# A change to a kernel

A Trainium2 kernel in Tile. Each change is traced through the code before it is run; then its result is given, and at the end why.

## The inputs

From the reference program:

~~~python
D_MODEL = 2048
BATCH = 1
SEQ = 256
DEPTH = 1
SSM_WIDTH = D_MODEL // 2
SSM_GROUP = 16
SSM_GROUPS = SSM_WIDTH // SSM_GROUP
SSM_STATE = 64
ATTN_WIDTH = D_MODEL - SSM_WIDTH
HEAD_DIM = 128
N_HEADS = ATTN_WIDTH // HEAD_DIM
DILATED_BRANCHES = ((128, 1), (512, 4), (2048, 16))
FFN_HIDDEN = ((8 * D_MODEL + 3 * 256 - 1) // (3 * 256)) * 256
IN_PROJ_WIDTH = SSM_WIDTH + 3 * ATTN_WIDTH
N_MOD = 6
DT_MIN = 1e-3
DT_MAX = 1e-1
NORM_EPS = 1e-6
MASK_VALUE = -1e30
CHUNK = 64
N_META = 16
D_MIX = D_MODEL
D_POOL = D_MIX // 2
POOL_WINDOWS = (2, 4, 8, 16)
N_POOL_GROUPS = len(POOL_WINDOWS)
POOL_GROUP = D_POOL // N_POOL_GROUPS
D_ATT = D_MIX - D_POOL
N_HEADS_2 = D_ATT // HEAD_DIM
D_IN = D_POOL + 3 * D_ATT + N_HEADS_2
D_FF = ((8 * D_MODEL // 3 + 255) // 256) * 256
Q_BLOCK = 128
EPS = 1e-6
_drawn_inputs = setup_inputs
def setup_inputs(seed=0):
    out = dict(first_inputs(seed))
    for name, value in second_inputs(seed + 1).items():
        if name != "x":
            out[name + "_2"] = value
    return out
def setup_inputs(seed=0):
    import zlib
    import numpy as np
    out = dict(_drawn_inputs(seed))
    spreads = {}
    factors = {'norm1_w': 8.0,
     'ssm_a_re': 64.0,
     'ssm_a_im': 64.0,
     'ssm_log_dt': 64.0,
     'ssm_b_re': 64.0,
     'ssm_b_im': 64.0,
     'ssm_c_re': 64.0,
     'ssm_c_im': 64.0,
     'q_norm_w': 8.0,
     'k_norm_w': 8.0,
     'norm2_w': 8.0,
     'ffn1_norm_2': 11.368,
     'q_norm_2': 128.667,
     'k_norm_2': 101.287,
     'ffn2_norm_2': 10.932,
     'mix_norm_2': 4.001,
     'b_forget_2': 33.024,
     'pool_scale_2': 8.0}
    for name, (base, spread) in spreads.items():
        noise = np.random.default_rng([zlib.crc32(name.encode()), seed]).standard_normal(out[name].shape)
        drawn = base * np.exp(spread * noise) if base else spread * noise
        out[name] = __import__('jax').numpy.asarray(drawn.astype(out[name].dtype))
    for name, factor in factors.items():
        out[name] = (out[name] * factor).astype(out[name].dtype)
    return out
~~~

## The kernel

This version passes the check below. Parts that the changes do not touch are left out, as marked.

~~~python
import math
from contextlib import ExitStack
import numpy as np
import concourse.bass as bass
import concourse.tile as tile
from concourse import mybir
F32 = mybir.dt.float32
F32R = mybir.dt.float32r
I32 = mybir.dt.int32
AF = mybir.ActivationFunctionType
ALU = mybir.AluOpType
AX = mybir.AxisListType
PSUM = bass.MemoryType.PSUM
P = 128
D = 2048
NK = D // P
S = 256
NM = 16
L = S + NM
FH = 5632
HEADS = 8
PAIRS = 32
# ... lines 23 to 31 left out
def const_table():
# ... lines 33 to 35 left out
    for col, t0, ns in ((0, 0, 128), (128, 128, 256)):
# ... lines 37 to 40 left out
        c[:, C_CNT + col:C_CNT + col + ns] = cnt
        c[:, C_DIST + col:C_DIST + col + ns] = np.where(cnt > 0, d, 1e32)
    c[:, C_MASK:C_MASK + 144] = np.where(np.arange(144)[None, :] <= t + NM, 0.0, -1e30)
    c[:, C_MASK + 144:C_MASK + 416] = np.where(np.arange(272)[None, :] <= t + NM + 128, 0.0, -1e30)
# ... lines 45 to 59 left out
class Net:
    def __init__(self, tc, a):
        self.tc, self.nc, self.a = tc, tc.nc, a
        self.items = []
        self.kt = 2
# ... lines 65 to 67 left out
        self.late, self.normed, self.adas, self.rank, self.evac = [], {}, {}, 0, 30
    def pool(self, name, bufs=1, psum=False, side=None):
        kw = dict(name=name, bufs=bufs)
        if psum:
            kw["space"] = PSUM
        if side:
            kw["side"] = side
        cm = self.tc.tile_pool(reuse_waits="tile", **kw)
        p = cm.__enter__()
        self.open[name] = cm
        return p
    def close(self, name):
        self.open.pop(name).__exit__(None, None, None)
    def do(self, fn):
        self.items.append((None, fn))
    def weight(self, src, *fns, raw=False):
        box = {}
        for i, fn in enumerate(fns):
            self.items.append(((src, raw, i, len(fns), box), fn))
    def collect(self, fn):
        old, self.items = self.items, []
        fn()
        new, self.items = self.items, old
        return new
    @staticmethod
    def weave(main, extra, a=0.0, b=1.0):
        n, m, out, j = len(main), len(extra), [], 0
        for i, it in enumerate(main):
            out.append(it)
            while j < m and (i + 1) / n >= a + (b - a) * (j + 1) / (m + 1):
                out.append(extra[j])
                j += 1
        return out + extra[j:]
    def fetch(self, src, raw, i, parts, box):
        _, x, y = src.shape
        if i == 0:
            if x * y > 1024 or self.half is None:
                t = self.rawp.tile([P, 2048], F32, tag="raw", name="raw")
# ... lines 106 to 111 left out
    def part(self, src, raw, i, parts, box):
        _, x, y = src.shape
        n = x // parts
        r = box["r"][:, i * n:(i + 1) * n]
        if raw:
            return r
        hl = self.hlp.tile([P, 2, 1024], F32R, tag="hl", name="hl")[:, :, :n * y].rearrange("p t (x y) -> p t x y", x=n)
        self.split(hl, r)
        return hl
    def look(self):
        spec = self.spec
        while self.near < len(spec) and (spec[self.near][1] or self.out <= 2) and self.near < self.holds[0]:
            while self.far < len(spec) and self.far <= self.near + 3:
                self.fetch(*spec[self.far])
                self.far += 1
            self.got[self.near] = self.part(*spec[self.near])
            self.out += not spec[self.near][1]
            self.near += 1
    def run(self):
        self.spec = [it[0] for it in self.items if it[0] not in (None, HOLD)]
        self.got, self.near, self.far, self.out, self.holds, at = {}, 0, 0, 0, [], 0
        for sp, fn in self.items:
            if sp == HOLD:
                self.holds.append(at + 1)
            at += sp not in (None, HOLD)
        self.holds.append(1 << 30)
        at = 0
        for sp, fn in self.items:
            if sp in (None, HOLD):
                if sp:
                    self.holds.pop(0)
                fn()
                continue
            self.look()
            self.out -= not sp[1]
# ... lines 147 to 153 stand in the diff
    def urgent(self, n, fn):
        def f(*args):
            if not n:
                return fn(*args)
            old, self.rank = self.rank, n
            with self.tc.high_priority(offset=n):
                fn(*args)
            self.rank = old
        return f
    def defer(self, n, fn):
        self.pending.append([n - 0.01, self.urgent(self.rank, fn)])
        return self.pending[-1]
    def force(self, task):
        for i, q in enumerate(self.pending):
            if q is task:
                self.pending.pop(i)[1]()
                return
    def flush(self):
        while self.pending:
            self.pending.pop(0)[1]()
# ... lines 174 to 178 left out
    def chunk(self, w, r0, c0, k0, k1, kk, xs, cols, done, st=None, stat="w", nc_=512):
        ka, kn = (0, kk) if isinstance(kk, int) else kk
        st = {} if st is None else st
        per = 512 // cols if cols <= 256 else 1
        nb = nc_ // P
        def bank(i):
            if i not in st:
                st[i] = self.psg.tile([P, 512], F32, tag="g", name="g")
            return st[i]
        def step(k, n):
            def fn(hl):
                if stat == "w":
                    for b in range(nb):
                        ps = bank(b // per)
                        o = ps[:, (b % per) * cols:(b % per + 1) * cols]
                        for i in range(n):
                            x = xs(k + i)
                            c = slice(b * P, (b + 1) * P)
                            self.mm3(o, hl[:, 0, i, c], hl[:, 1, i, c], x[:, 0], x[:, 1],
                                     k + i == ka and b % per == 0, k + i == kn - 1 and b % per == per - 1)
                        if k + n == kn and b % per == per - 1:
                            self.urgent(self.evac, done)(b // per, ps)
                else:
                    for t in range(2):
                        ps = bank(t)
                        c = slice(t * P, (t + 1) * P)
                        for i in range(n):
                            x = xs(k + i)
                            self.mm3(ps, x[:, 0, c], x[:, 1, c], hl[:, 0, i], hl[:, 1, i], k + i == ka, k + i == kn - 1)
                        if k + n == kn:
                            self.urgent(self.evac, done)(t, ps)
            return fn
        k = k0
        while k < k1:
            n = min(self.kt, k1 - k)
            src = w[r0 + k * P:r0 + (k + n) * P, c0:c0 + nc_].rearrange("(k p) n -> p k n", p=P)
            self.weight(src, *[step(k + i, min(2, n - i)) for i in range(0, n, 2)])
            k += n
        return st
    def split(self, hl, x):
        self.nc.scalar.activation(hl[:, 0], x, AF.Copy)
        self.nc.vector.tensor_tensor(hl[:, 1], x, hl[:, 0].bitcast(F32), op=ALU.subtract)
# ... lines 221 to 254 left out
    def setup(self):
# ... lines 256 to 261 left out
        self.adp = self.pool("ada")
        cst = self.cp.tile([P, C_N], F32, name="cst")
        crow = self.cp.tile([NK, P], F32, name="crow")
# ... lines 265 to 274 left out
        for t, x in ((self.ones, 1.0), (self.onesd, 1.0 / D), (self.onesh, 1.0 / P), (self.eps, EPS),
# ... lines 276 to 278 left out
        self.psa = self.pool("psa", 4, psum=True)
# ... lines 280 to 282 left out
        self.qkt = up.tile([P, 16, S], F32, name="qk1")
        self.x1 = self.pool("x1")
        self.hp = self.pool("res", side="right")
        self.h = self.hp.tile([P, NK, L], F32, name="h")
        self.sp = self.pool("ssm", side="right")
        tp = self.tp = self.pool("start", side="right")
        self.xt = []
        for t in range(2):
            x = tp.tile([P, D], F32, name=f"xt{t}")
            nc.sync.dma_start(x, a["x"][0, t * P:(t + 1) * P, :])
            self.xt.append(x)
        pc = self.psa.tile([P, 512], F32, tag="a", name="ps_c")
        nc.tensor.transpose(pc[:, :NK], crow, self.id[:NK, :NK])
        self.cs = self.vp.tile([P, 16, 63], F32, name="cs")
        nc.gpsimd.memset(self.cs, 0.0)
        s.activation(self.cs[:, :, 31], pc[:, :NK], AF.Silu)
        nc.scalar.dma_start(cst[:, P:], a["cst"][:, P:])
        self.xin = [None] * NK
        rows = tp.tile([P, P], F32, name="rows")
        nc.gpsimd.memset(rows, 0.0)
        at, col = 0, {}
        for n in ("norm1_w", "norm2_w", "ffn1_norm_2", "mix_norm_2", "ffn2_norm_2", "pool_scale_2", "ssm_d",
                  "q_norm_w", "k_norm_w", "q_norm_2", "k_norm_2"):
            x = a[n]
            x = x.rearrange("o (k p) -> (o k) p", p=P) if len(x.shape) == 2 else \
                x.rearrange("o (k b) c -> (o k) (b c)", b=8)
            m = x.shape[0]
            nc.scalar.dma_start(rows[at:at + m, :], x)
            col[n] = (at, at + m)
            at += m
        brow = tp.tile([96, P], F32, name="brow")
        nc.scalar.dma_start(brow, a["b_ada"].rearrange("o (k p) -> (o k) p", p=P))
        self.rows, self.brow, self.col = rows, brow, col
    def vectors(self):
        nc, v = self.nc, self.nc.vector
        rows, brow, col = self.rows, self.brow, self.col
# ... lines 319 to 323 left out
        V = lambda n: vec[:, col[n][0]:col[n][1]]
# ... lines 325 to 329 left out
        for i, (n, f) in enumerate((("q_norm_w", -0.5 * QS), ("k_norm_w", -0.5), ("q_norm_2", -0.5 * QS),
# ... lines 331 to 335 left out
    def x_norm(self, t):
        nc, tp = self.nc, self.tp
        s, v = nc.scalar, nc.vector
        if t == 0:
            self.rx = self.x1.tile([P, S], F32, name="rx")
        j = tp.tile([P, D], F32, tag="xj", name="xj")
        ss = tp.tile([P, 1], F32, tag="ss", bufs=2, name="ss")
        s.activation(j, self.xt[t], AF.Square, accum_out=ss)
        v.tensor_scalar(ss, ss, 1.0 / D, None, op0=ALU.mult)
        r = self.rsqrt(tp, ss, 1, EPS, f"x{t}")
        dg = tp.tile([P, P], F32, tag="dg", bufs=2, name="dg")
# ... lines 347 to 350 left out
    def x_turn(self, i):
        nc = self.nc
        ps = self.psa.tile([P, 512], F32, tag="a", name="ps_x")
        if i == 8:
            m = self.tp.tile([P, D], F32, tag="xj", name="meta")[:NM]
            nc.scalar.dma_start(m, self.a["meta_tokens_2"])
            self.meta = m
        elif i == 9:
            for k in range(NK):
                nc.tensor.transpose(ps[:, k * NM:(k + 1) * NM], self.meta[:, k * P:(k + 1) * P], self.id[:NM, :NM])
            nc.scalar.copy(self.h[:, :, :NM], ps[:, :NK * NM].rearrange("p (k t) -> p k t", k=NK))
            self.close("start")
        else:
# ... lines 364 to 366 left out
            nc.scalar.copy(self.h[:, k:k + 4, NM + t * P:NM + (t + 1) * P], ps.rearrange("p (a b) -> p a b", a=4))
    def ada_wide(self, c0, w=512):
        nc = self.nc
        st = {}
        n = 512 * self.kt // w
        def step(k):
            def fn(raw):
                for i in range(n):
                    r = raw[:, i, :]
                    if k + i == 0:
                        st["a"] = self.adp.tile([P, w], F32, tag="adw", bufs=1, name="ada_acc")
                        nc.vector.tensor_scalar(st["a"], r, self.cs[:, 0, 31:32], None, op0=ALU.mult)
                    else:
                        nc.vector.scalar_tensor_tensor(st["a"], r, self.cs[:, k + i, 31:32], st["a"], op0=ALU.mult,
                                                       op1=ALU.add)
                if k + n == NK:
                    self.defer(1, col)
            return fn
        def col():
            pc = self.psa.tile([P, 512], F32, tag="a", name="ps_adc")
            m, b = c0 // P, w // P
            for i in range(b):
                nc.tensor.matmul(pc[:, i:i + 1], st["a"][:, i * P:(i + 1) * P], self.ones[:, 0:1], start=True, stop=True)
            self.have |= set(range(m, m + b))
            nc.vector.tensor_tensor(self.mod[:, m:m + b], pc[:, 0:b], self.bada[:, m:m + b], op=ALU.add)
        wa = self.a["w_ada"][0]
        for k in range(0, NK, n):
            self.weight(wa[k * P:(k + n) * P, c0:c0 + w].rearrange("(k p) n -> p k n", p=P), step(k), raw=True)
    def ada_part(self, *c0, n=256):
        nc = self.nc
        st = {}
        R, B = len(c0), n // P
        m0, dm = c0[0] // P, (c0[-1] - c0[0]) // P // max(R - 1, 1)
        def step(r, k):
            def fn(raw):
                if r == k == 0:
                    st["a"] = self.psa.tile([P, 512], F32, tag="a", name="ps_ada")
                for j in range(4):
# ... lines 405 to 413 stand in the diff
            for b in range(B):
                nc.tensor.matmul(pc[:, b * R:(b + 1) * R], sb[:, b * P:(b + 1) * P], self.cst[:, C_SEL:C_SEL + R], start=True,
                                 stop=True)
            v = lambda t: t[:, m0:m0 + 16 * R].rearrange("p (r b) -> p r b", r=R)[:, :, :B] if dm == 16 else \
                t[:, m0:m0 + B * R].rearrange("p (r b) -> p r b", r=R)
            assert R == 1 or dm == 16 or dm == B
            for c in c0:
                self.have |= set(range(c // P, c // P + B))
            nc.vector.tensor_tensor(v(self.mod), pc[:, :B * R].rearrange("p (b r) -> p r b", r=R), v(self.bada), op=ALU.add)
        w = self.a["w_ada"][0]
        for r, c in enumerate(c0):
            for k in range(0, NK, 4):
                src = w[k * P:(k + 4) * P, c:c + n].rearrange("(k p) n -> p k n", p=P)
                self.weight(src, step(r, k), raw=True)
    def ssm_setup(self):
        nc, a = self.nc, self.a
        v, s = nc.vector, nc.scalar
        sp = self.sp
        tp = self.tp0
        raw = tp.tile([32, 3, P], F32, name="s_raw")
# ... lines 434 to 443 left out
        are, aim, ldt = prm[:, 0:32], prm[:, 32:64], prm[:, 64:96]
# ... lines 445 to 466 left out
        bre, bim = sp.tile([P, 32], F32, name="s_abr"), sp.tile([P, 32], F32, name="s_abi")
        mul(bre, mag, cs)
        mul(bim, mag, sn)
        self.r2 = sp.tile([P, 32], F32, name="s_r2")
# ... lines 471 to 489 left out
        self.fa = sp.tile([P, PAIRS, 8], F32, name="s_fa")
        self.fb = sp.tile([P, PAIRS, 16], F32, name="s_fb")
# ... lines 492 to 498 left out
    def ssm_load(self, nm):
        nc, a = self.nc, self.a
        if nm == "b_re":
            self.tp0 = self.pool("ssm0", side="right")
            self.comp, self.sw = {}, {}
        tp = self.tp0
        w = tp.tile([32, 2048], F32, tag="s_w", bufs=1, name="s_w")
        if nm[0] == "b":
            nc.scalar.dma_start(w, a["ssm_" + nm][0].rearrange("(i g) n c -> i (g n c)", g=2))
            wv = w.rearrange("p (m c) -> p c m", c=16)
        else:
            for g in range(2):
                nc.scalar.dma_start(w.rearrange("p (c g n) -> p c g n", g=2, c=16)[:, :, g],
                                    a["ssm_" + nm][0].rearrange("(i g) c n -> i g c n", g=2)[:, g])
            wv = w.rearrange("p (c m) -> p c m", c=16)
        self.sw[nm] = wv
    def ssm_turn(self, nm):
        nc, a, tp, comp, s = self.nc, self.a, self.tp0, self.comp, self.nc.scalar
        wv = self.sw.pop(nm)
        if True:
# ... lines 519 to 521 left out
            comp[nm] = tp.tile([P, 16, PAIRS], F32, name="s_" + nm)
            s.copy(comp[nm].rearrange("p a b -> p (a b)"), ps)
    def ssm_bc(self):
        sp, tp, v, comp = self.sp, self.tp0, self.nc.vector, self.comp
        bre, bim, zr, zi = self.bcz
        mul = lambda o, x, y: v.tensor_tensor(o, x, y, op=ALU.mult)
        B = self.B = sp.tile([P, 2, 2, 16, PAIRS], F32, name="s_B")
        C = self.C = sp.tile([P, 4, 16, PAIRS], F32, name="s_C")
# ... lines 530 to 543 left out
        cmul(B[:, 0, 1], B[:, 1, 1], zr, zi, comp["b_re"], comp["b_im"])
        cmul(B[:, 0, 0], B[:, 1, 0], bre, bim, B[:, 0, 1], B[:, 1, 1])
        cmul(C[:, 0], C[:, 1], bre, bim, comp["c_re"], comp["c_im"], neg=True)
        v.tensor_copy(C[:, 2], comp["c_re"])
        v.tensor_scalar(C[:, 3], comp["c_im"], -1.0, None, op0=ALU.mult)
        self.close("ssm0")
    def ssm_buffers(self):
        nc = self.nc
        sp = self.sj = self.pool("ssmj", side="right")
        self.hst = [sp.tile([P, 4, P + 1], F32, name=f"s_h{i}") for i in range(2)]
        for t in self.hst:
            nc.gpsimd.memset(t[:, :, 0:1], 0.0)
        self.zb = sp.tile([P, 2, 4, 2, 2, 16], F32, name="s_zb")
        self.zc = [sp.tile([P, 4, 4, 2, 16], F32, name=f"s_zc{i}") for i in range(2)]
        self.d0 = sp.tile([P, 4, P], F32, name="s_d0")
        self.us = sp.tile([P, 4, P], F32, name="s_us")
        for t in [self.zb, self.d0, self.us] + self.zc:
            nc.gpsimd.memset(t, 0.0)
    def ssm(self, j):
# ... lines 563 to 565 left out
        T = lambda n, sh, bufs=1: self.sj.tile(sh, F32, tag="j_" + n, bufs=bufs, name="j_" + n)
# ... lines 567 to 577 left out
        def s0():
            zb, zc = self.zb, self.zc[j % 2]
            for g in range(2):
                h = slice(64 * g, 64 * g + 64)
                for ri in range(2):
                    s.copy(zb[h, ri, :, :, g, :], self.B[h, ri, :, :, pr].rearrange("p l c i -> p i l c"))
                s.copy(zc[h, :, :, g, :], self.C[h, :, :, pr].rearrange("p x c i -> p x i c"))
# ... lines 585 to 593 left out
        def s1():
# ... lines 595 to 608 left out
            Z["k0"] = T("k0", [P, 4, 32], 2)
            v.tensor_tensor(Z["k0"], pk[:, None, :32].to_broadcast([P, 4, 32]),
                            self.cst[:, C_BM:C_BM + P].rearrange("p (i c) -> p i c", i=4), op=ALU.mult)
        def s2():
            W, us = Z["W"], self.us
            s.copy(self.d0[:, :, 1:], self.r2[:, pr, None].to_broadcast([P, 4, P - 1]))
            Sx = Z["S"] = []
            for ri in range(2):
# ... lines 617 to 620 left out
                Sx.append(ps.rearrange("p (i k) -> p i k", i=4))
# ... lines 622 to 626 left out
        def s3():
            t1, t2, t3 = Z["t"]
            Sx, sn, cs = Z["S"], Z["sn"], Z["cs"]
# ... lines 630 to 647 left out
        def s6():
            zc = self.zc[j % 2]
            py = self.psa.tile([P, 512], F32, tag="a", name="ps_y")
            mm(py[:, 0:P], Z["k0"].rearrange("p i c -> p (i c)"), u[:, 0, :], start=True, stop=False)
# ... lines 652 to 658 left out
            v.scalar_tensor_tensor(u.rearrange("p a b -> p (a b)"), u.rearrange("p a b -> p (a b)"), self.dskip[:, j:j + 1],
                                   py[:, :S], op0=ALU.mult, op1=ALU.add)
        return [self.urgent(0, f) for f in (load, s0, s1, s2, s3, s4, s5, s6)]
    def qk_norm(self, i):
        nc, tp = self.nc, self.ap
        s, v = nc.scalar, nc.vector
        for x in range(2):
            dst = self.qkt[:, 8 * x + 2 * i:8 * x + 2 * i + 2].rearrange("p a b -> p (a b)")
            sq = tp.tile([P, 512], F32, tag="qk_sq", bufs=2, name="qk_sq")
# ... lines 668 to 676 left out
            self.defer(1, rest)
            self.late.append(rest)
    def attn1(self, h):
# ... lines 680 to 685 left out
        T = lambda n, sh, bufs=2: tp.tile(sh, F32, tag="a1_" + n, bufs=bufs, name="a1_" + n)
# ... lines 687 to 694 left out
        for t, c in enumerate(halves):
            v.tensor_reduce(sm[:, t:t + 1], p[:, c], axis=AX.X, op=ALU.max, negate=True)
        for t, c in enumerate(halves):
            s.activation(p[:, c], p[:, c], AF.Exp, bias=sm[:, t:t + 1])
        for t, c in enumerate(halves):
# ... lines 700 to 702 left out
        for t, c in enumerate(halves):
            s.activation(p[:, c], p[:, c], AF.Copy, scale=sm[:, 4 + t:5 + t])
        pts = T("pt", [P, 384])
        def turn():
            pt = self.psa.tile([P, 512], F32, tag="a", name="ps_pt")
            for i, c in enumerate((0, 128, 256)):
                nc.tensor.transpose(pt[:, i * P:(i + 1) * P], p[:, c:c + P], self.id)
            s.copy(pts, pt[:, :384])
        def out():
# ... lines 712 to 715 left out
            self.split(self.att[h], po[:, :S])
        self.defer(2, turn)
        self.defer(3, out)
    def block1(self):
        nc, a = self.nc, self.a
        v, s = nc.vector, nc.scalar
        w_in = a["w_in"][0]
        qkt = self.qkt
        def xs(k):
            if not self.xin[k]:
                build_xin(k - k % 2, k - k % 2 + 2)()
# ... lines 727 to 741 left out
                s.copy(o, ps) if first else v.tensor_tensor(o, ps, o, op=ALU.add)
            return f
        def ev_qk(c, x, first):
            def f(b, ps):
                j = 8 * x + 4 * c + 2 * b
                o = qkt[:, j:j + 2].rearrange("p a b -> p (a b)")
                s.copy(o, ps) if first else v.tensor_tensor(o, ps, o, op=ALU.add)
            return f
        def build_xin(k0, k1):
            def f():
                if self.xin[k0]:
                    return
                self.force(self.adas[P * k0])
                n = k1 - k0
                g = self.vp.tile([P, 4], F32, tag="g1", bufs=2, name="g1")[:, :n]
                v.scalar_tensor_tensor(g, self.mod[:, 16 + k0:16 + k1], 1.0, self.norm1[:, k0:k1], op0=ALU.add, op1=ALU.mult)
                for k in range(k0, k1):
                    t = self.vp.tile([P, L], F32, tag="sq", bufs=2, name="h1")[:, :S]
                    v.scalar_tensor_tensor(t, self.h[:, k, NM:], g[:, k - k0:k - k0 + 1], self.rx, op0=ALU.mult, op1=ALU.mult)
                    x = self.xin[k] = self.x1.tile([P, 2, S], F32R, name=f"xin{k}")
# ... lines 762 to 798 stand in the diff
        bl = []
        w = C(lambda: ada_xin(0, 2, bl))
        self.items += self.weave(w, [D_(f) for f in pre], 0.1, 0.5)
        w = C(lambda: ada_xin(2, 4, bl))
        w = self.weave(w, [D_(lambda i=i: self.x_turn(i)) for i in range(2, 10)], 0.0, 0.9)
        self.items += self.weave(w, C(lambda: u_part(0, 0, 2)), 0.43, 0.85)
        ld, tn = (lambda n: lambda: self.ssm_load(n)), (lambda n: lambda: self.ssm_turn(n))
# ... lines 806 to 861 stand in the diff
                    j = 4 * n + 2 * b + i
                    assert gate + j in self.have
                    v.scalar_tensor_tensor(self.h[:, j, NM:], ps[:, i * S:(i + 1) * S], self.mod[:, gate + j:gate + j + 1],
                                           self.h[:, j, NM:], op0=ALU.mult, op1=ALU.add)
                    if then:
                        then(j)
            return f
        def ev_glu(c):
            def f(b, ps):
                t = self.yp.tile([P, 2, 2, P], F32, tag="sg", bufs=2, name="sg")
                tf = t.rearrange("p a b c -> p (a b c)")
                s.activation(tf, ps, AF.Sigmoid)
                j = 4 * c + 2 * b
                v.tensor_tensor(tf, tf, self.u[:, j:j + 2].rearrange("p a b c -> p (a b c)"), op=ALU.mult)
                for i in range(2):
                    d = self.act[j + i]
                    src = t[:, i].rearrange("p t k -> p k t")
                    o = lambda x: d[:, x].rearrange("p (k t) -> p k t", t=2)
                    s.copy(o(0), src)
                    v.tensor_tensor(o(1), src, o(0).bitcast(F32), op=ALU.subtract)
            return f
        def near(j):
# ... lines 884 to 905 stand in the diff
            self.g2 = self.vp.tile([P, NK], F32, name="g2")
            v.scalar_tensor_tensor(self.g2, self.mod[:, 64:80], 1.0, self.norm2, op0=ALU.add, op1=ALU.mult)
            self.close("yp")
            self.close("attn")
            self.close("u")
            self.close("ada")
            self.xp = self.pool("xp", side="left")
            self.fp = self.adp = self.pool("ffn", side="right")
            self.rb = self.rms(False, self.look)
            self.close("psa")
            self.close("psg")
            self.psg = self.pool("psg", 6, psum=True)
            self.psa = self.pool("psa", 2, psum=True)
            for k in range(0, 8, 2):
                build2(k)()
        def build2(k0):
            def f():
                for k in range(k0, k0 + 2):
                    t = self.fp.tile([P, S], F32, tag="h2", bufs=2, name="h2")
                    v.scalar_tensor_tensor(t, self.h[:, k, NM:], self.g2[:, k:k + 1], self.rb, op0=ALU.mult, op1=ALU.mult)
                    self.xin[k] = x = self.xp.tile([P, 2, L], F32R, tag="xin", bufs=NK, name="xin")
                    self.shifted(x[:, :, :S], t, self.mod[:, 48 + k:49 + k])
            return f
        self.items.append((HOLD, pre_ffn))
        self.kt = 4
        w = self.collect(lambda: self.ffn(a["w_ffn_gate"][0], a["w_ffn_up"][0], a["w_ffn_down"][0], S, None,
                                          ev_out_f=lambda n, half: ev_out(80, n, (lambda j: self.scaled(j, self.ffn1n, 0, L))
                                                                          if half else None)))
        for i in range(8, NK, 2)[::-1]:
            w.insert((i - 8) // 2 + 1, D_(build2(i)))
        g = 256 * 0
        self.items += C(lambda: [self.ada_part(5 * D + c) for c in range(0, g, 256)])
        wide = C(lambda: [self.ada_wide(5 * D + c, min(512, D - c)) for c in range(g, D, 512)])
        self.items += self.weave(w, wide, 0.15, 0.36)
    def square(self, j, t0, n):
        nc = self.nc
        h = self.h[:, j, t0:t0 + n]
        if j == 0:
            self.acc = self.vp.tile([P, L], F32, tag="acc", name="acc")[:, :n]
            nc.scalar.activation(self.acc, h, AF.Square)
            return
        sq = self.vp.tile([P, L], F32, tag="sq", bufs=2, name="sq")[:, :n]
        nc.scalar.activation(sq, h, AF.Square)
        nc.vector.tensor_tensor(self.acc, self.acc, sq, op=ALU.add)
    def rms(self, full=True, then=None):
        n = self.acc.shape[1]
# ... lines 952 to 956 left out
    def scaled(self, j, g, t0, n):
        nc = self.nc
        x = self.xin[j] = self.xp.tile([P, 2, L], F32R, tag="xin", bufs=NK, name="xin")
# ... lines 960 to 963 left out
        self.square(j, t0, n)
    def set_rb(self):
        def f():
            self.rb = self.rms()
        self.defer(2, f)
    def ffn(self, wg, wu, wd, n, scaled, ev_out_f, stat="w"):
        nc = self.nc
        v, s = nc.vector, nc.scalar
        per = 2 if n == S else 1
        xs = lambda k: self.xin[k][:, :, :n]
        hid = {}
        sg = {}
        def ev_gate(c):
            def f(b, ps):
                w = per * n
                t = self.fp.tile([P, w], F32, tag="sg%d" % per, bufs=6 // per, name="sg")
# ... lines 980 to 986 left out
        def ev_up(c):
            def f(b, ps):
                w = per * n
                t = sg.pop((c, b))
                if scaled:
                    r = self.fp.tile([P, w], F32, tag="up", bufs=2, name="up")
# ... lines 993 to 996 left out
                for i in range(per):
                    d = self.fp.tile([P, 2, L], F32R, tag="hid", bufs=24, name="hid")
                    self.split(d[:, :, :n], t[:, i * n:(i + 1) * n])
# ... lines 1000 to 1002 left out
        for half, nch in enumerate((6, 5)):
            k0 = 4 * c
            for _ in range(nch):
                self.chunk(wg, 0, 512 * c, 0, NK, NK, xs, n, ev_gate(c))
                self.chunk(wu, 0, 512 * c, 0, NK, NK, xs, n, ev_up(c))
                c += 1
            kn = 4 * nch
            for m in range(4):
                self.chunk(wd, k0 * P, 512 * m, 0, kn, kn, lambda k, k0=k0: hid[k0 + k][:, :, :n], n,
                           ev_out_f(m, half), stat=stat)
# ... lines 1013 to 1016 left out
    def block2(self):
# ... lines 1018 to 1028 left out
        def mix():
            self.flush()
            self.close("ffn")
            self.close("psa")
            self.close("psg")
            self.psg = self.pool("psg", 5, psum=True)
            self.psa = self.pool("psa", 3, psum=True)
            self.fp = self.pool("mix", side="right")
# ... lines 1037 to 1040 left out
        w_in = a["w_in_2"][0]
        xs = lambda k: self.xin[k]
        xq = lambda k: self.xin[k][:, :, NM:]
        st = {}
        def f_load():
            fw = self.fp.tile([P, NK, 8], F32, name="fw")
            nc.scalar.dma_start(fw, w_in[:, 4096:4104].rearrange("(k p) n -> p k n", p=P))
# ... lines 1048 to 1051 left out
            fr = st["fr"] = self.fp.tile([P, 2, NK, P], F32R, tag="A", name="fr")
# ... lines 1053 to 1056 left out
        def f_gate():
            fr = st["fr"]
            ps = self.psa.tile([P, 512], F32, tag="a", name="ps_f")
            for k in range(NK):
                x = self.xin[k]
                self.mm3(ps[:, :L], fr[:, 0, k], fr[:, 1, k], x[:, 0], x[:, 1], k == 0, k == NK - 1)
            tt = self.fp.tile([P, 8, L], F32, tag="B", name="f_t")
# ... lines 1064 to 1089 left out
            self.att = self.fp.tile([P, 8, 2, S], F32R, tag="A", name="att")
            self.att = [self.att[:, i] for i in range(8)]
            self.p2 = self.fp.tile([P, 8, L], F32, tag="B", name="p2")
        def ev_qk2(kind, c):
            n = S if kind == "q" else L
            per = 2 if kind == "q" else 1
            wcol = 2 if kind == "q" else 3
            def f(b, ps):
                w = n * per
                d = self.fp.tile([P, w], F32, tag=kind + "2", bufs=4 if kind == "q" else 8, name="qk2")
                rb = self.rb[:, None, NM:].to_broadcast([P, 2, S]) if kind == "q" else self.rb
                v.tensor_tensor(self.v2(d, per), self.v2(ps[:, :w], per), rb, op=ALU.mult)
                sq = self.fp.tile([P, 512], F32, tag="sq2", bufs=2, name="sq2")[:, :w]
# ... lines 1103 to 1108 left out
                self.defer(1 + b * 0.5, rest)
# ... lines 1110 to 1112 left out
        def ev_v2(c):
            def f(b, ps):
                t = self.fp.tile([P, L], F32, tag="vf", bufs=3, name="vf")
                v.tensor_tensor(t, ps[:, :L], self.rb, op=ALU.mult)
                def rest():
                    pt = self.psa.tile([P, 512], F32, tag="a", name="ps_vt")
                    nc.tensor.transpose(pt[:, 0:128], t[:, NM:NM + P], self.id)
                    nc.tensor.transpose(pt[:, 128:256], t[:, NM + P:], self.id)
                    nc.tensor.transpose(pt[0:NM, 256:384], t[:, 0:NM], self.id)
                    vt = self.fp.tile([P, 3, P], F32, tag="vt", bufs=8, name="vt")
                    s.copy(vt[:, 0:2].rearrange("p a b -> p (a b)"), pt[:, 0:256])
                    s.copy(vt[0:NM, 2], pt[0:NM, 256:384])
                    self.vt2[4 * c + b] = vt
                self.defer(1 + b * 0.5, rest)
# ... lines 1127 to 1131 left out
        for c in range(2):
            self.chunk(w_in, 0, 2048 + 512 * c, 0, NK, NK, xs, L, ev_qk2("k", c))
            if c == 0:
                self.do(f_gate)
            self.chunk(w_in, 0, 3072 + 512 * c, 0, NK, NK, xs, L, ev_v2(c))
            self.chunk(w_in, 0, 1024 + 512 * c, 0, NK, NK, xq, S, ev_qk2("q", c))
            if c == 0:
                m0 = len(self.items)
        m1 = len(self.items)
        for c in range(2):
            self.chunk(w_in, 0, 512 * c, 0, NK, NK, xs, L, ev_p(c))
        m2 = len(self.items)
        ins = [(m0 + 1 + (m1 - m0 - 1) * i // 4, i) for i in range(4)]
        ins += [(m1 + 1 + (m2 - m1 - 1) * i // 4, 4 + i) for i in range(4)]
        for p, i in sorted(ins, reverse=True):
            self.items.insert(p, (None, lambda i=i: self.attn2(i)))
        def ev_add(n, last):
            def f(b, ps):
                for i in range(2):
                    j = 4 * n + 2 * b + i
                    v.tensor_tensor(self.h[:, j, NM:], self.h[:, j, NM:], ps[:, i * S:(i + 1) * S], op=ALU.add)
                    if last:
                        self.scaled(j, self.ffn2n, NM, S)
            return f
        def new_xp():
            self.flush()
            self.close("mix")
            self.xp = self.pool("xp", side="right")
        for n in range(4):
            self.chunk(a["w_out_2"][0], 1024, 512 * n, 0, 8, 8, lambda k: self.att[k], S, ev_add(n, 0))
# ... lines 1162 to 1164 left out
        def pool_step(g0):
            def fn(hl):
                for g in range(g0, g0 + 2):
                    ps = self.psg.tile([P, 512], F32, tag="g", name="g")
                    for b in range(2):
                        for k in range(2):
# ... lines 1171 to 1173 left out
                            self.mm3(ps[:, b * S:(b + 1) * S], hl[:, 0, kk, c], hl[:, 1, kk, c], x[:, 0], x[:, 1],
                                     k == 0 and b == 0, k == 1 and b == 1)
                    for b in range(2):
# ... lines 1177 to 1179 left out
                        s.activation(d[:, 0], ps[:, b * S:(b + 1) * S], AF.Copy, scale=sc)
                        v.scalar_tensor_tensor(d[:, 1], ps[:, b * S:(b + 1) * S], sc, d[:, 0].bitcast(F32), op0=ALU.mult,
# ... lines 1182 to 1184 left out
        for n in range(4):
            self.chunk(a["w_out_2"][0], 0, 512 * n, 0, 8, 8, lambda k: self.act[k], S, ev_add(n, 1))
            if n == 0:
                self.items.insert(-2, (None, new_xp))
        def pre():
            self.flush()
            self.close("win")
            self.close("psa")
            self.close("psg")
            self.psg = self.pool("psg", 6, psum=True)
            self.psa = self.pool("psa", 2, psum=True)
            self.fp = self.pool("ffn2", side="right")
            self.set_rb()
            self.res = [self.fp.tile([P, D], F32, name=f"res{t}") for t in range(2)]
            def turn(t, k):
                ps = self.psa.tile([P, 512], F32, tag="a", name="ps_r")
                for i in range(4):
                    nc.tensor.transpose(ps[:, i * P:(i + 1) * P], self.h[:, k + i, NM + t * P:NM + (t + 1) * P], self.id)
                s.copy(self.res[t][:, k * P:(k + 4) * P], ps)
            for i in range(8):
                self.defer(10 + 3 * i, lambda i=i: turn(i // 4, 4 * (i % 4)))
# ... lines 1206 to 1214 left out
        self.ffn(a["ffn2_w_gate_2"][0], a["ffn2_w_up_2"][0], a["ffn2_w_down_2"][0], S, True, ev_fin, stat="x")
    def attn2(self, h):
# ... lines 1217 to 1219 left out
        T = lambda n, sh, bufs=2: tp.tile(sh, F32, tag="a2_" + n, bufs=bufs, name="a2_" + n)
# ... lines 1221 to 1223 left out
        for t, (c0, c1) in enumerate(parts):
# ... lines 1225 to 1230 left out
        for t, (c0, c1) in enumerate(parts):
            v.tensor_reduce(sm[:, t:t + 1], p[:, c0:c1], axis=AX.X, op=ALU.max, negate=True)
        for t, (c0, c1) in enumerate(parts):
            s.activation(p[:, c0:c1], p[:, c0:c1], AF.Exp, bias=sm[:, t:t + 1], accum_out=sm[:, 2 + t:3 + t])
        v.reciprocal(sm[:, 4:6], sm[:, 2:4])
        for t, (c0, c1) in enumerate(parts):
# ... lines 1237 to 1301 left out
~~~

## The check

Each version is built for the chip and then run in the instruction-level simulator with its race detector on. The run must end, and the outputs must be finite and agree with the reference within bounds. A version can fail by a data race, a semaphore race, a deadlock, NaN or inf, wrong values, a read of memory that it has not written, or a refusal by the build. The simulator fills memory that was never written with NaN and refuses most reads of bytes that still belong to an earlier tile. Tile gives a tile its slot at its first write; tiles of one tag take their slots in the order in which the code first writes them, while other ready work may be reordered; a deadlock over slots is found when the kernel is built.

## Change 1, to the kernel above

~~~diff
--- before.py
+++ after.py
@@ -147,7 +147,7 @@
             fn(self.got.pop(at))
             at += 1
             for q in self.pending:
-                q[0] -= 0.2 if sp[1] else 1.0
+                q[0] -= (0.2 if sp[0].shape[1] * sp[0].shape[2] <= 1024 else 1.0) if sp[1] else 1.0
             while any(q[0] <= 0 for q in self.pending):
                 self.pending.pop(next(i for i, q in enumerate(self.pending) if q[0] <= 0))[1]()
         self.flush()
@@ -405,9 +405,11 @@
                     nc.tensor.matmul(st["a"][32 * j:32 * j + 32, :n], self.cs[:, k + j, 31 - r:63 - r], raw[:, j, :],
                                      start=r == k == 0, stop=r == R - 1 and k == 12, tile_position=(0, 32 * j))
                 if r == R - 1 and k == 12:
-                    sb = self.adp.tile([P, 256], F32, tag="ada", bufs=1, name="ada_sb")
+                    sb = self.adp.tile([P, 512], F32, tag="ada", bufs=1, name="ada_sb")
                     nc.scalar.copy(sb[:, :n], st["a"][:, :n])
-                    self.adas[c0[0]] = self.defer(0.3, self.urgent(0, lambda: col(sb)))
+                    task = self.defer(0.3, self.urgent(0, lambda: col(sb)))
+                    for b in range(B):
+                        self.adas[c0[0] + b * P] = task
             return fn
         def col(sb):
             pc = self.psa.tile([P, 512], F32, tag="a", name="ps_adc")
@@ -762,37 +764,29 @@
                     self.shifted(x, t, self.mod[:, k:k + 1])
             return self.urgent(0, f)
         D_ = lambda f: (None, f)
-        cuts = ((0, 4), (4, 8), (8, NK))
+        cuts = ((0, 4), (4, 8), (8, 12), (12, NK))
         def u_part(g, k0, k1, st=[{}, {}]):
             for c in range(2):
                 self.chunk(w_in, 0, 512 * c, k0, k1, cuts[g], xs, S, ev_u(c, g == 0), st[c])
                 if k1 == cuts[g][1]:
                     st[c] = {}
-        nc_ = (2, 2, 6)
         def vqk_part(g):
             ch = [(3072, lambda x: ev_v(0, x), "x"), (3584, lambda x: ev_v(1, x), "x")]
             for c in range(2):
                 for x in range(2):
                     ch.append((1024 + 1024 * x + 512 * c, lambda y, c=c, x=x: ev_qk(c, x, y), "w"))
-            for i, (c0, ev, st_) in enumerate(ch):
-                if i >= nc_[g]:
-                    continue
-                k0 = cuts[g][0]
-                if g == 2 and i >= nc_[1]:
-                    k0 = cuts[1][0]
-                if g and i >= nc_[0]:
-                    k0 = 0
-                self.chunk(w_in, 0, c0, k0, cuts[g][1], (k0, cuts[g][1]), xs, S, ev(k0 == 0), stat=st_)
+            for c0, ev, st_ in ch:
+                self.chunk(w_in, 0, c0, *cuts[g], cuts[g], xs, S, ev(g == 0), stat=st_)
         def ada(m, c0, c1, wide=0):
             for c in range(m * D + c0, m * D + c1, 512):
-                self.ada_wide(c) if wide else self.ada_part(c, c + 256)
-        def ada_xin(k0, k1, builds):
-            for k in range(k0, k1, 2):
+                self.ada_wide(c) if wide else self.ada_part(c, n=512)
+        def ada_xin(k0, k1, builds, n=2):
+            for k in range(k0, k1, n):
                 at = len(self.items)
-                self.ada_part(P * k, D + P * k)
-                if builds:
-                    self.items.insert(at + 4, D_(builds.pop()))
-                builds.append(build_xin(k, k + 2))
+                self.ada_part(P * k, D + P * k, n=P * n)
+                for b in builds:
+                    self.items.insert(at + 4, D_(b))
+                builds[:] = [build_xin(i, i + 2) for i in range(k, k + n, 2)]
             return builds
         C = self.collect
         pre = [self.vectors] + [f for i in range(2) for f in (lambda i=i: self.x_turn(i), lambda i=i: self.x_norm(i))]
@@ -806,56 +800,27 @@
         no = lambda: None
         t = [ld("b_re"), self.ssm_setup, tn("b_re"), ld("b_im"), no, tn("b_im"), ld("c_re"), no, tn("c_re"), ld("c_im"), no,
              tn("c_im"), self.ssm_bc]
-        w = C(lambda: (u_part(0, 2, cuts[0][1]), vqk_part(0)))
-        w1 = self.weave(w, C(lambda: ada_xin(4, 8, bl)), 0.06, 1)
-        w = C(lambda: (u_part(1, *cuts[1]), vqk_part(1)))
-        w2 = self.weave(w, C(lambda: ada_xin(8, 16, bl)), 0, 0.95)
-        self.items += self.weave(w1 + w2, [D_(f) for f in t], 0.08, 0.74)
-        kinds = [[i for i, x in enumerate("101000010001") if x == y] for y in "01"]
-        kinds = [C(lambda: [ada(2 + i // 4, 512 * (i % 4), 512 * (i % 4) + 512, y) for i in kinds[y]]) for y in range(2)]
-        more = self.weave(kinds[0], kinds[1], 0.3, 1)
-        nm = [2, 48, 30, 0]
-        nm = [sum(nm[:i]) for i in range(5)]
-        part = lambda i: more[nm[i]:nm[i + 1]] if i < 4 else more[nm[4]:]
-        w = self.weave(C(lambda: u_part(2, *cuts[2])), part(0))
+        self.kt = 4
+        w0 = []
+        for g in range(3):
+            w = C(lambda: (u_part(g, 2 if g == 0 else cuts[g][0], cuts[g][1]), vqk_part(g)))
+            w0 += self.weave(w, C(lambda: ada_xin(4 * g + 4, 4 * g + 8, bl, 4)), 0.02, 0.9)
+        self.items += self.weave(w0, [D_(f) for f in t], 0.05, 0.6)
+        gates = C(lambda: ada(2, 0, D))
+        more = C(lambda: (ada(3, 0, D), ada(4, 0, 1024)))
+        more = more[:16] + self.weave(more[16:], C(lambda: ada(4, 1024, D, 1)))
         J = [self.ssm(j) for j in range(8)]
-        w = w[:1] + [D_(bl.pop())] + w[1:]
+        w = C(lambda: u_part(3, *cuts[3]))
+        w = w[:1] + [D_(b) for b in bl] + w[1:]
         self.items += self.weave(w, [D_(f) for f in (self.ssm_buffers, J[0][1], J[0][2])], 0, 0.1)
         self.do(J[0][0])
-        w = self.weave(C(lambda: vqk_part(2)), part(1))
-        stages = []
-        for j in range(8):
-            stages.append(J[j][3])
-            if j:
-                stages.append(J[j - 1][7])
-            if j < 7:
-                stages += [lambda j=j: (J[j + 1][0](), J[j + 1][1]()), J[j][4], J[j + 1][2]]
-            else:
-                stages.append(J[j][4])
-            stages += J[j][5:7]
-        stages.append(J[7][7])
-        tail = D_(stages[-1])
-        w = self.weave(w, [D_(f) for f in stages[:-1]] + [tail], 0.1, 0.92)
-        def gelu():
-            self.flush()
-            self.close("ssmj")
-            self.close("ssm")
-            self.yp = self.pool("yp", side="right")
-            y = [self.yp.tile([P, 2, S], F32R, name=f"yg{i}") for i in range(8)]
-            self.yg = y
-            for i in range(0, 8, 4):
-                uu = self.u[:, i:i + 4].rearrange("p a b c -> p (a b c)")
-                s.activation(uu, uu, AF.Gelu_apprx_tanh)
-            for i in range(8):
-                self.split(y[i], self.u[:, i].rearrange("p a b -> p (a b)"))
-        w.insert(max(len(w) - 1, w.index(tail) + 1), D_(gelu))
+        w = C(lambda: vqk_part(3))
+        self.kt = 2
         def mid():
             self.flush()
             self.close("x1")
             self.ap = self.pool("attn")
-            self.act = [self.ap.tile([P, 2, S], F32R, name=f"act{i}") for i in range(16)]
-            self.att = self.act[8:]
-        self.items += w + [D_(mid)]
+            self.att = [self.ap.tile([P, 2, S], F32R, name=f"att{i}") for i in range(8)]
         def ev_out(gate, n, then=None):
             def f(b, ps):
                 for i in range(2):
@@ -884,22 +849,47 @@
             if j == 9:
                 s.activation(self.spare, self.h[:, j, NM:NM + 1], AF.Abs_reciprocal_sqrt, scale=0.0, bias=self.eps)
                 v.tensor_scalar(self.eps, self.spare, EPS, None, op0=ALU.min)
-        def third():
+        def glu_out():
             for c in range(2):
                 self.chunk(a["ssm_w_glu"][0], 0, 512 * c, 0, 8, 8, lambda k: self.yg[k], S, ev_glu(c))
             for n in range(4):
-                self.chunk(a["w_out"][0], 0, 512 * n, 0, 8, 8, lambda k: self.act[k], S, ev_out(32, n))
-        def fourth():
+                self.chunk(a["w_out"][0], 0, 512 * n, 0, 8, 8, lambda k: self.act[k], S,
+                           ev_out(32, n, lambda j: (self.square(j, NM, S), near(j))))
+        def att_out():
             for n in range(4):
-                self.chunk(a["w_out"][0], 1024, 512 * n, 0, 8, 8, lambda k: self.att[k], S,
-                           ev_out(32, n, lambda j: (self.square(j, NM, S), near(j))))
+                self.chunk(a["w_out"][0], 1024, 512 * n, 0, 8, 8, lambda k: self.att[k], S, ev_out(32, n))
+        stages = []
+        for j in range(8):
+            stages.append(J[j][3])
+            if j:
+                stages.append(J[j - 1][7])
+            if j < 7:
+                stages += [lambda j=j: (J[j + 1][0](), J[j + 1][1]()), J[j][4], J[j + 1][2]]
+            else:
+                stages.append(J[j][4])
+            stages += J[j][5:7]
+        stages.append(J[7][7])
+        def gelu():
+            self.flush()
+            self.close("ssmj")
+            self.close("ssm")
+            self.yp = self.adp = self.pool("yp", side="right")
+            self.act = [self.yp.tile([P, 2, S], F32R, name=f"act{i}") for i in range(8)]
+            y = [self.yp.tile([P, 2, S], F32R, name=f"yg{i}") for i in range(8)]
+            self.yg = y
+            for i in range(0, 8, 4):
+                uu = self.u[:, i:i + 4].rearrange("p a b c -> p (a b c)")
+                s.activation(uu, uu, AF.Gelu_apprx_tanh)
+            for i in range(8):
+                self.split(y[i], self.u[:, i].rearrange("p a b -> p (a b)"))
         at = [D_(self.urgent(60, lambda i=i: self.qk_norm(i))) for i in range(4)]
         hd = [D_(self.urgent(60, lambda i=i: self.attn1(i))) for i in range(8)]
         at = [at[0], at[1], hd[0], hd[1], at[2], hd[2], hd[3], at[3], hd[4], hd[5], hd[6], hd[7]]
-        w = self.weave(C(third), at, 0, 0.81)
-        w = self.weave(w, part(2))
-        w += self.weave(C(fourth), part(4), 0.15, 1)
-        self.items += w
+        w = self.weave(w, gates[:10]) + [D_(mid)]
+        w += self.weave(gates[10:] + more[:8], at)
+        w += self.weave(C(att_out), more[8:16])
+        self.items += self.weave(w, [D_(f) for f in stages] + [D_(gelu)], 0.02, 0.97)
+        self.items += self.weave(C(glu_out), more[16:], 0, 0.9)
         def pre_ffn():
             self.flush()
             assert self.have >= set(range(48, 80))
~~~

### Trace

1. Hunks in order.
   - `run`: raw items with `shape[1] * shape[2] > 1024` now age deferred tasks by 1.0, not 0.2.
   - `ada_part`: `ada_sb` becomes [P, 512], and one task is filed under B keys of `adas`.
   - Projection: four K cuts; `vqk_part` loses its skipping; `ada` uses n=512; `ada_xin` takes a width and a list of builds.
   - Order: `kt = 4` in the early part. New order: u, then qkv, `mid`, attention, `att_out`, with the SSM stages woven through, then `gelu` and `glu_out`.
   - Pools: `act` moves from "attn" to "yp", and `adp` becomes "yp" in `gelu`.

2. Ageing. `sp` is `(src, raw, i, parts, box)`, so `sp[0].shape` is [P, x, y]. For ada n=256 the product is 4*256 = 1024, which keeps 0.2. For n=512 it is 2048, so 1.0. `defer(0.3, ...)` starts at 0.29, and for n=512 the decrement after the same item runs `col`. By then `sb` has been copied, because the copy precedes `defer` in `fn`. The wide version's `defer(1, col)` likewise runs after its last accumulation. Both are in order.

3. `ada_part`, R=1, n=512. Each matmul writes `st["a"][32*j:32*j+32, :512]`, which is 2048 bytes, exactly one bank. `start` is true at k=0 for each of the four quadrants. The Trainium skill's PSUM page limits the clearing to the bank and the quadrants written, so no quadrant clears another. In `col`, B=4 and b=3 reads `sb[:, 384:512]`, within 512. `dm` = 0 takes the else branch, `t[:, m0:m0+4]`, and the assert holds by R == 1.

4. R=2, n=512, as in `ada_xin`. `start` is true only for r=0, k=0, and row 1 of each quadrant comes from the `31 - r` shift. `r=1` starts without the flag and adds to zeros or to its own row. dm = 16; for k=12 the slice is `t[:, 12:44]`, viewed as [2, 16] and cut to 4, inside the 96 columns. `pc` gets 8 columns, in four finished groups of two. Shapes match `bada`.

5. Can `self.force(self.adas[P * k0])` meet a missing key? `ada_part(0)` and `ada_part(256)` with n=256 file keys 0, 128 and 256, 384. With n=512, k=4 files 512, 640, 768, 896, so `build_xin(6, 8)` finds 768. Ada columns 4..8 are woven into group 0, and `weave` returns `out + extra[j:]`, so they finish before group 1 calls `xs(4)`. The last group asks for 1536 and 1792, filed by k=12 within group 2. `force` compares by identity, and a task already popped is harmless. Closed.

6. `builds[:] = [...]` mutates `bl` at collection time, while each inserted `D_(b)` holds its own function. After g=2, `bl` is builds (12,14) and (14,16), placed after the first item of `u_part(3)`; that first item builds 12 through `xs` if needed, and `if self.xin[k0]: return` stops a second build.

7. Chunks. `u_part(0, 0, 2)` was collected under kt=2 and keeps its banks in `st[c]`; `u_part(0, 2, 4)` takes n=2 and reaches `k + n == kn` = 4. For cut (12, 16), kt=4 gives one source [P, 4, 512] of 2048 elements and two parts of k=12,13 and k=14,15; `hl` holds 2*512 = 1024. `start` is at k=12 and `stop` at 15. `ev(g == 0)` copies first and adds three times, for all six blocks. No contraction range is missed or doubled.

8. `mid` now precedes `gelu`. It closes "x1" after `vqk_part(3)`, the last reader of `xin`. `build_xin` reads `self.h` before any `ev_out` changes it. The stages take temporaries from `self.sj`. Left and right pools are closed separately, each from its top: x1 then attn on the left, ssmj then ssm then yp on the right.

9. Attention placement. Main is `gates[10:] + more[:8]`, 6 + 8 = 14 raw items of weight 1.0, with 12 extras. Extra j falls after item ceil(14*(j+1)/13): qk0 at 2, qk1 at 3, hd0 at 4, hd1 at 5, qk2 at 6, hd2 at 7, hd3 at 8, qk3 at 9, hd4..hd7 at 10..13. Each `qk_norm` deferral of 0.99 expires one item later: qk0's after item 3, before hd0; qk3's after item 10, before hd6 at 12.

10. Do two-deep attention buffers overflow? hd4 sets `turn` at 1.99 after item 10; it runs after item 12, before hd6 is reached. hd5's runs after 13, before hd7. `out` for hd4 is first in `pending` after item 13 and precedes `turn` of hd5. With the old 0.2 these would have piled up; the new ageing rule prevents that.

11. Is `att[7]` written before `att_out` reads it? hd7 comes after item 13. Item 14 leaves 0.99 and 1.99. `att_out` has kt=2: item 0 reads k=0,1 and then `turn` runs; item 1 reads k=2,3 and then `out` runs. The first extra from `more[8:16]` comes only after item 1. k=6,7 is item 3. `att[6]` is written after item 0. Both are written under `self.att` before the read.

12. PSUM "a" has four slots. An open ada group holds one and `Sx` holds two from `s2` to `s3`, leaving one for `s6`, `turn`, `out` or `col`. `turn` allocates and drains in one call. Ada groups follow one another, and wide ada accumulates in SBUF, so there is never a second open ada bank. The bodies of `s1`, `qk_norm` and the start of `attn1` are left out; no printed line holds a second bank across calls.

13. `look` advances freely through raw items, so a run of over 14 raw loads is requested early. Their slots free in order as the ada matmuls consume them, and those matmuls depend on their own loads and, at the first write of a group, on a slot of "a". The opening ada items form a similar raw run, two loads to a raw tile, released by their own consumers. No cycle follows.

14. Coverage. `gates` is 4*4 = 16 items and sets 32..47 before `att_out`. `more` is 16 + 8 part items plus 2*4 wide items (kt=4 at collection). Slices [:8], [8:16], [16:] cover all 32, setting 48..79. `flush` precedes the assert in `pre_ffn`. The wide accumulators are first written after `gelu`, in "yp", which stays open until `pre_ffn`.

15. `act` is allocated in `gelu`, after every stage and before `glu_out`; `ev_glu` writes 0..7. `square` moves to `glu_out`, now the second and final addition to `h`, with j=0 first, so the norm sees the complete residual.

16. Space. "attn" holds 8*2048 = 16384 bytes plus temporaries beside ssm and ssmj, where x1 held 1024 + 16*2048 = 33792. That leaves 17408 for temporaries; printed ones are `qk_sq` 4096 and `pt` 3072, the rest are left out. "yp" gains 16384 + 4096 while "attn" loses 16384 and ssm is gone. The total cannot be formed.

17. No fault stands on the printed lines. The riskiest access is the read of `att[7]` in `att_out` item 3, closed by `self.defer(3, out)` ageing by 1.0 per item and firing after item 1. The remaining doubts are SBUF space beside the SSM pools and the "a" banks. The forecast is a pass.

Verdict before the run: it passes the check (chance of passing: 77 in 100).

### Result

The version passed the check. It also gave the right result on a Trainium2 chip.

## Why change 1 passed

A near version deadlocked:

~~~text
DeadlockException: Deadlock detected!
Tile a1_p_3249 (needed by I-3250, InstTensorScalarPtr from kernel.py::694) is waiting for a slot of tag 'a1_p' (without tag= or offset=, a tile's tag is its name) of pool 'attn' (bufs=2); all of that tag's slots are held by a1_p_3123, a1_p_3165.
Tile j_sn_3890 (needed by I-3892, InstTensorTensor from kernel.py::588) is waiting for a slot of tag 'j_sn' (without tag= or offset=, a tile's tag is its name) of pool 'ssmj' (bufs=2); all of that tag's slots are held by j_sn_3336, j_sn_3552.
[cut]
~~~

From that version to this one:

~~~diff
--- before.py
+++ after.py
@@ -148,5 +148,5 @@
             at += 1
             for q in self.pending:
-                q[0] -= 0.2 if sp[1] else 1.0
+                q[0] -= (0.2 if sp[0].shape[1] * sp[0].shape[2] <= 1024 else 1.0) if sp[1] else 1.0
             while any(q[0] <= 0 for q in self.pending):
                 self.pending.pop(next(i for i, q in enumerate(self.pending) if q[0] <= 0))[1]()
~~~

The attention heads now run between raw ada loads: `w += self.weave(gates[10:] + more[:8], at)`. Each `attn1` defers `turn` at 1.99 and `out` at 2.99, and `turn` reads `p` in its transposes, so a head's `a1_p` slot stays held until the transposes of its `turn` have finished. The message gives that tag `bufs=2`.

The n=512 loads are [P, 4, 512], a product of 2048, so the changed line ages the queue by 1.0 per item. A head's `turn` then fires two such items later, before the head after next asks for its tile.

The near version subtracted 0.2 for every raw item. 1.99 then needs ten raw items, while the eight heads sit within about ten. A third head reaches its first `a1_p` write with two earlier tiles still waiting for `turn` calls that stand later in the code. The message shows this: `a1_p_3249` waits while `a1_p_3123` and `a1_p_3165` hold both slots. The `j_sn` wait is likely a consequence, since the SSM stages are woven into the same stretch and take slots of the same PSUM tag "a"; the cut message does not show that chain. The deciding rule, two slots held until their last reader, where that reader cannot be scheduled ahead of the waiting write, comes from the message and from `turn`; the ageing comes from the code. The deadlock was found at build, so nothing of it reached a chip.

The trace in hindsight. The forecast was right. Step 10 decided it: it set the 1.99 of `turn` against the 1.0 ageing and said that with 0.2 the calls would pile up, which the near version's message confirms for `a1_p`. The order in step 9 holds: `qk_norm(3)` stands after item 9, its deferral expires after item 10, and hd6 stands at 12. Steps 12 and 16 rested on left-out bodies of `s1`, `qk_norm` and `attn1` and on an unformed total; the pass settles that the build found room and no slot cycle.

To carry over. When deferred work that releases a tile is aged per item, and its producers are moved among items of another kind, count the items until the release against the tag's slots.
